# A change to a kernel

A Trainium2 kernel in Tile. Each change is traced through the code before it is run; then its result is given, and at the end why.

## The inputs

From the reference program:

~~~python
D_MODEL = 1024
BATCH = 1
SEQ = 1024
DEPTH = 2
DEC_BATCH = 1
DEC_SEQ = 64
PAST_LEN = 256
CHUNK = 64
N_MIXERS = 2
N_ATTN = (DEPTH + 1) // 2
N_HGRN = DEPTH // 2
N_HEADS = 16
N_KV = 4
HEAD_DIM = 64
GROUP = N_HEADS // N_KV
ROT_DIM = HEAD_DIM // 4
ROPE_THETA = 500000.0
WINDOW = 128
WIN_CHUNKS = WINDOW // CHUNK
Q_DIM = N_HEADS * HEAD_DIM
KV_DIM = N_KV * HEAD_DIM
HG_EXPAND = 128
HG_HEADS = D_MODEL // HG_EXPAND
HG_DK = HG_EXPAND
HG_DV = D_MODEL // HG_HEADS
HG_F = HG_HEADS * HG_DK
D_FF = 4 * D_MODEL
EPS = 1e-5
kernel_name = "hybrid_swa_sink_hgrn2_stream_step"
_drawn_inputs = setup_inputs
def setup_inputs(seed: int = 0) -> dict:
    key = jax.random.key(seed)
    ks = jax.random.split(key, 20)
    f32 = jnp.float32
    def nrm(k, shape, scale):
        return jax.random.normal(k, shape, f32) * scale
    cache_rows = min(WINDOW, PAST_LEN)
    return {
        "x_prompt": nrm(ks[0], (BATCH, SEQ, D_MODEL), 1.0),
        "x_sample": nrm(ks[1], (DEC_BATCH, DEC_SEQ, D_MODEL), 1.0),
        "cache_k": nrm(ks[2], (N_ATTN, DEC_BATCH, cache_rows, N_KV, HEAD_DIM), 1.0),
        "cache_v": nrm(ks[3], (N_ATTN, DEC_BATCH, cache_rows, N_KV, HEAD_DIM), 1.0),
        "state_s": nrm(ks[4], (N_HGRN, DEC_BATCH, HG_HEADS, HG_DK, HG_DV), 0.5),
        "mixer_norm": 1.0 + nrm(ks[5], (DEPTH, D_MODEL), 0.01),
        "mlp_norm": 1.0 + nrm(ks[6], (DEPTH, D_MODEL), 0.01),
        "attn_w_qkv": nrm(ks[7], (N_ATTN, D_MODEL, Q_DIM + 2 * KV_DIM), D_MODEL ** -0.5),
        "attn_w_o": nrm(ks[8], (N_ATTN, Q_DIM, D_MODEL), Q_DIM ** -0.5),
        "attn_sinks": nrm(ks[9], (N_ATTN, N_HEADS), 0.5),
        "hgrn_w_in": nrm(ks[10], (N_HGRN, D_MODEL, 2 * HG_F + 2 * D_MODEL), D_MODEL ** -0.5),
        "hgrn_lb": nrm(ks[11], (N_HGRN, HG_F), 1.0),
        "hgrn_out_norm": 1.0 + nrm(ks[12], (N_HGRN, HG_DV), 0.01),
        "hgrn_w_o": nrm(ks[13], (N_HGRN, D_MODEL, D_MODEL), D_MODEL ** -0.5),
        "mlp_w_up": nrm(ks[14], (DEPTH, D_MODEL, D_FF), D_MODEL ** -0.5),
        "mlp_w_down": nrm(ks[15], (DEPTH, D_FF, D_MODEL), D_FF ** -0.5),
        "final_norm": 1.0 + nrm(ks[16], (D_MODEL,), 0.01),
    }
def setup_inputs(seed=0):
    import zlib
    import numpy as np
    out = dict(_drawn_inputs(seed))
    spreads = {}
    factors = {'state_s': 7.595,
     'mixer_norm': 5.296,
     'mlp_norm': 4.599,
     'attn_sinks': 8.0,
     'hgrn_out_norm': 8.0,
     'final_norm': 5.687}
    for name, (base, spread) in spreads.items():
        noise = np.random.default_rng([zlib.crc32(name.encode()), seed]).standard_normal(out[name].shape)
        drawn = base * np.exp(spread * noise) if base else spread * noise
        out[name] = __import__('jax').numpy.asarray(drawn.astype(out[name].dtype))
    for name, factor in factors.items():
        out[name] = (out[name] * factor).astype(out[name].dtype)
    return out
~~~

## The kernel

This version passes the check below. Parts that the changes do not touch are left out, as marked.

~~~python
import math
from contextlib import ExitStack
import concourse.bass as bass
import concourse.tile as tile
from concourse import mybir
from concourse.masks import make_identity
F32 = mybir.dt.float32
F32R = mybir.dt.float32r
U8 = mybir.dt.uint8
BF16 = mybir.dt.bfloat16
AF = mybir.ActivationFunctionType
ALU = mybir.AluOpType
AX = mybir.AxisListType
PSUM = bass.MemoryType.PSUM
P = 128
D = 1024
KT = D // P
TP = 1024
TS = 64
T = TP + TS
CH64 = ((0, 384), (384, 384), (768, 320))
CH3 = ((0, 364), (364, 362), (726, 362))
CHF = ((0, 416), (416, 416), (832, 256))
NH = 16
NKV = 4
HD = 64
NF = 32
EPS = 1e-5
NLEV = 5
NA = 6
class Trunk:
    def __init__(self, ctx, tc, A, O):
        self.ctx, self.tc, self.nc, self.A, self.O = ctx, tc, tc.nc, A, O
        nc = self.nc
        self.cp = ctx.enter_context(tc.tile_pool(name="const", bufs=1))
        self.wp = ctx.enter_context(tc.tile_pool(name="weights", bufs=2))
        cp = self.cp
        nc.scalar.preload_act_table_set("natural_log_exp_and_others")
        self.mm = ctx.enter_context(tc.tile_pool(name="mm", bufs=3, space=PSUM))
        self.more, self.turn = None, 0
        self.queue = nc.sync
        self.xp = [None] * 4
        self.xh = [cp.tile([P, T], F32R, name=f"xh{k}") for k in range(KT)]
        self.xl = [cp.tile([P, T], F32R, name=f"xl{k}") for k in range(KT)]
        self.ident = cp.tile([P, P], F32, name="ident")
        self.ones = cp.tile([P, P], F32, name="ones")
        self.eps = cp.tile([P, 1], F32, name="eps")
        self.gains = cp.tile([P, 5, KT], F32, name="gains")
        nc.sync.dma_start(self.gains[:], A["gains"])
    def new_norm(self):
        self.due = {0, 1, 2}
        self.ss = self.rstd = self.cp.tile([P, T], F32, name="ss", tag="ss")
    def pair(self, p, dt=F32):
        return self.cp.tile([P, 2, T], dt, name=f"pair{p}", tag=f"pair{p}")
    def x(self, k):
        return self.xp[k // 2][:, k % 2, :]
    def consts(self):
        nc = self.nc
        make_identity(nc, self.ident[:])
        nc.vector.memset(self.ones[:], 1.0)
        nc.vector.memset(self.eps[:], EPS)
    def weight(self, src, n=8, into=None):
        nc = self.nc
        hi, lo = into or (self.wp.tile([P, 8, P], F32R, name=f"w{t}", tag=f"w{t}") for t in ("hi", "lo"))
        for a in range(0, n, 4):
            b = min(4, n - a)
            raw = self.wp.tile([P, 4, P], F32, name="raw", tag="raw", bufs=3)
            self.queue.dma_start(raw[:, :b, :], src[:, a:a + b, :])
            nc.scalar.copy(hi[:, a:a + b, :], raw[:, :b, :])
            nc.vector.tensor_sub(lo[:, a:a + b, :], raw[:, :b, :], hi[:, a:a + b, :].bitcast(F32))
        return [(hi[:, k, :], lo[:, k, :]) for k in range(n)]
    def product(self, w, ins, c, ps=None):
        nc = self.nc
        s, n = self.CH[c]
        ps = ps or self.bank()
        last = len(ins) - 1
        for i, ((wh, wl), (ih, il)) in enumerate(zip(w, ins)):
            nc.tensor.matmul(ps[:, :n], wh, ih[:, s:s + n], start=i == 0, stop=False)
            nc.tensor.matmul(ps[:, :n], wh, il[:, s:s + n], start=False, stop=False)
            nc.tensor.matmul(ps[:, :n], wl, ih[:, s:s + n], start=False, stop=i == last)
        return ps[:, :n], s, n
    def scaled(self, c):
        if c in self.due:
            self.due.remove(c)
            self.norm_scale(c)
    def bank(self):
        self.turn = (self.turn + 1) % 8
        pool = self.more if self.more and self.turn < 5 else self.mm
        return pool.tile([P, 512], F32, name="mm", tag="mm")
    def xin(self):
        return [(self.xh[k], self.xl[k]) for k in range(KT)]
    def scale_part(self, gi, k, c):
        nc = self.nc
        s, n = self.CH[c]
        x = self.x(k)[:, s:s + n]
        g = self.gains[:, gi, k:k + 1]
        nc.scalar.activation(self.xh[k][:, s:s + n], x, AF.Copy, scale=g)
        nc.vector.scalar_tensor_tensor(self.xl[k][:, s:s + n], x, g, self.xh[k][:, s:s + n].bitcast(F32),
                                       ALU.mult, ALU.subtract)
    def square_part(self, k, c, sq=None):
        nc = self.nc
        s, n = self.CH[c]
        x = self.x(k)[:, s:s + n]
        if k == 0:
            nc.scalar.activation(self.ss[:, s:s + n], x, AF.Square)
        else:
            sq = sq or self.small(n, k % 2)
            nc.scalar.activation(sq[:, :n], x, AF.Square)
            return nc.vector.tensor_add(self.ss[:, s:s + n], self.ss[:, s:s + n], sq[:, :n])
    def small(self, n, i):
        if n <= 8:
            return self.wp.tile([P, 8], F32, name="s", tag=f"s{i}", bufs=1)
        if n <= 384:
            return self.wp.tile([P, 384], F32, name="n", tag=f"n{i}", bufs=1)
        return self.big.tile([P, 512], F32, name="m", tag=f"m{i}", bufs=1)
    def inv_root(self, out, ps, n, dim):
        nc = self.nc
        v, y = self.small(n, 0), self.small(n, 1)
        nc.scalar.activation(out, ps, AF.Ln, bias=self.eps[:, 0:1], scale=1.0 / dim)
        nc.vector.tensor_scalar(v[:, :n], ps, 1.0 / dim, EPS, ALU.mult, ALU.add)
        nc.scalar.activation(out, out, AF.Exp, scale=-0.5)
        nc.scalar.activation(y[:, :n], out, AF.Square)
        nc.vector.tensor_mul(y[:, :n], y[:, :n], v[:, :n])
        nc.vector.tensor_scalar(y[:, :n], y[:, :n], -0.5, 1.5, ALU.mult, ALU.add)
        nc.vector.tensor_mul(out, out, y[:, :n])
    def norm_scale(self, c):
        nc = self.nc
        s, n = self.CH[c]
        ps = self.bank()
        nc.tensor.matmul(ps[:, :n], self.ones[:], self.ss[:, s:s + n], start=True, stop=True)
        self.inv_root(self.rstd[:, s:s + n], ps[:, :n], n, D)
    def split(self, k, c):
        nc = self.nc
        s, n = self.CH[c]
        nc.scalar.copy(self.xh[k][:, s:s + n], self.x(k)[:, s:s + n])
        nc.vector.tensor_sub(self.xl[k][:, s:s + n], self.x(k)[:, s:s + n], self.xh[k][:, s:s + n].bitcast(F32))
    def attention(self):
        nc, tc, A, O = self.nc, self.tc, self.A, self.O
        with ExitStack() as ctx:
            ap = ctx.enter_context(tc.tile_pool(name="attn", bufs=1))
            self.CH = CH64
            psA = ctx.enter_context(tc.tile_pool(name="psA", bufs=1, space=PSUM))
            self.xp = [self.pair(p) for p in range(4)]
            self.queue = nc.gpsimd
            wv = [self.weight(A["w_qkv"][0])]
            for c, (s, n) in enumerate(self.CH):
                for h in range(4):
                    nc.sync.dma_start(self.xp[h][:, :, s:s + n], A["x"][:, 2 * h:2 * h + 2, s:s + n])
                if c == 0:
                    wv.append(self.weight(A["w_qkv"][1]))
            self.consts()
            self.new_norm()
            vt = ap.tile([P, 2, T], F32, name="vt", tag="qs", bufs=2)
            ps = []
            for c in range(3):
                for k in range(KT):
                    self.scale_part(0, k, c)
                for t in range(2):
                    b = psA.tile([P, 512], F32, name="v", tag=("sc", "pt")[c - 1], bufs=2) if c else None
                    ps.append(self.product(wv[t], self.xin(), c, b)[0])
            for c in range(3):
                for k in range(KT):
                    self.square_part(k, c, k and ap.tile([P, 384], F32, name="sq", tag=f"t{k % 2}", bufs=3))
            for c, (s, n) in enumerate(self.CH):
                self.scaled(c)
                for t in range(2):
                    nc.vector.tensor_mul(vt[:, t, s:s + n], ps[2 * c + t], self.rstd[:, s:s + n])
            sink = ap.tile([P, 8], F32, name="sink")
            nsink = ap.tile([P, 8], F32, name="nsink")
            nc.sync.dma_start(sink[:], A["sinks"])
            nc.vector.tensor_scalar(nsink[:], sink[:], -1.0, None, ALU.mult)
            tab = self.pair(3)
            cr, sr = tab[:, 0, :], tab[:, 1, :]
            nc.sync.dma_start(tab[:], A["rope"])
            for c, (s, n) in enumerate(self.CH):
                nc.vector.tensor_mul(cr[:, s:s + n], cr[:, s:s + n], self.rstd[:, s:s + n])
                nc.vector.tensor_mul(sr[:, s:s + n], sr[:, s:s + n], self.rstd[:, s:s + n])
            vtok = ap.tile([P, 10, 256], F32, name="vtok")
            nc.vector.memset(vtok[0:64, 9, :], 0.0)
            nc.sync.dma_start(vtok[:, 8, :], A["cache_v"])
            ptts = self.cp.tile([P, T], F32, name="ptts", tag="ss")
            ptts = [ptts[:, 384 * u:384 * u + 384].rearrange("p (n t) -> p n t", t=P) for u in range(2)]
            pbuf = [ap.tile([P, 2, 384], F32, name=f"p{i}") for i in range(2)]
            vone = [ap.tile([P, 2, 64], F32, name=f"vone{i}") for i in range(3)]
            for t in pbuf + vone:
                nc.gpsimd.memset(t[:], 0.0)
            def values(t):
                nc.sync.dma_start(O["v"][t], vt[:, t, TP - 128:T])
                for b in range(0, 9, 4):
                    pt = psA.tile([P, 4, P], F32, name="pt", tag="pt", bufs=2)
                    if b < 8:
                        for i in range(4):
                            nc.tensor.transpose(pt[:, i, :], vt[:, t, (b + i) * P:(b + i + 1) * P], self.ident[:])
                        nc.scalar.copy(vtok[:, b:b + 4, t * P:(t + 1) * P], pt[:])
                    else:
                        nc.tensor.transpose(pt[:, 0, :], vt[:, t, T - P:T], self.ident[:])
                        nc.scalar.copy(vtok[64:, 9, t * P:(t + 1) * P], pt[64:, 0, :])
            kd = [ap.tile([P, 1216], F32, name=f"kd{g}") for g in range(NKV)]
            for g in range(NKV):
                nc.sync.dma_start(kd[g][:, T:], A["cache_k"][g])
            def rope(pa, pb, place):
                wa, wb = self.weight(A["w_qkv"][pa]), self.weight(A["w_qkv"][pb])
                for c in range(3):
                    ps, s, n = self.product(wa, self.xin(), c)
                    t0 = ap.tile([P, 384], F32, name="t0", tag="t0", bufs=3)[:, :n]
                    t1 = ap.tile([P, 384], F32, name="t1", tag="t1", bufs=3)[:, :n]
# ... lines 207 to 210 left out
                    for half, (u, tab_, op) in enumerate(((t0, sr, ALU.subtract), (t1, cr, ALU.add))):
                        t2 = ap.tile([P, 384], F32, name="t2", tag="t2", bufs=2)[:, :n]
# ... lines 213 to 216 left out
            def place_k(half, u, s, n):
                for j in range(NKV):
                    src = u[32 * j:32 * j + 32, :]
                    for r in (32 * half, 64 + 32 * half):
                        (nc.gpsimd if r < 64 else nc.sync).dma_start(kd[j][r:r + 32, s:s + n], src)
                if s + n == T:
                    nc.sync.dma_start(O["k"][half], u[:, TP - 128 - s:n])
            for i, _ in enumerate(rope(2, 3, place_k)):
                if i < 2:
                    values(i)
            def q_group(g, qs):
                qs.append(ap.tile([P, 17, 2, 64], F32, name="qs", tag="qs", bufs=2))
                def place_q(half, u, s, n):
                    for j in range(4):
                        src = u[32 * j:32 * j + 32, :].rearrange("p (c t) -> p c t", t=64)
                        r = 64 * (j // 2) + 32 * half
                        dst = qs[0][r:r + 32, s // 64:(s + n) // 64, j % 2, :]
                        (nc.gpsimd if g == 0 and r >= 64 else nc.sync).dma_start(dst, src)
                yield from rope(4 + 2 * g, 5 + 2 * g, place_q)
            def heads(g, qs):
                o = self.xp[g] = self.pair(g)
                def scores(m):
                    cs = (2 * m, 2 * m + 1) if m < 8 else (16,)
                    ni = len(cs)
                    if m < 8:
                        vo, dv = vone[m % 3], slice(g * 64, g * 64 + 64)
                        nc.gpsimd.tensor_copy(vo[:64, 0, :], vtok[:64, m, dv])
                        if m:
                            nc.gpsimd.tensor_copy(vo[64:, 1, :], vtok[64:, m - 1, dv])
                    nmax = ap.tile([P, 2, 2], F32, name="nmax", tag="nmax", bufs=3)
                    den = ap.tile([P, 2, 2], F32, name="den", tag="den", bufs=3)
                    es = ap.tile([P, 2, 2], F32, name="es", tag="es", bufs=3)
                    ps = [psA.tile([P, 2, 256], F32, name="sc", tag="sc", bufs=2) for u in range(2)]
                    sp = []
                    for i, c in enumerate(cs):
                        w0 = max(0, c - 2)
                        k0, kn = (TP, 192) if c == 16 else (w0 * 64, (c + 1 - w0) * 64)
                        off = 192 if c == 16 else 192 * (i + 1) - kn
                        for u in range(2):
                            r = slice(64 * u, 64 * u + 64)
                            st = qs[0][r, c, :, :].rearrange("p h t -> p (h t)")
                            nc.tensor.matmul(ps[u][:, i, :kn], st, kd[g][r, k0:k0 + kn], start=True, stop=True)
                        sp.append((kn, off))
                    for u in range(2):
                        if m == 0:
                            for i, (kn, _) in enumerate(sp):
                                nc.vector.reduce_max(nmax[:, u, i:i + 1], ps[u][:, i, :kn], axis=AX.X)
                        else:
                            nc.vector.reduce_max(nmax[:, u, :ni], ps[u][:, :ni, :192], axis=AX.X)
                    ns = nsink[:, 2 * g:2 * g + 2].unsqueeze(2).to_broadcast([P, 2, ni])
                    sk = sink[:, 2 * g:2 * g + 2].unsqueeze(2).to_broadcast([P, 2, ni])
                    nc.vector.scalar_tensor_tensor(nmax[:, :, :ni], nmax[:, :, :ni], -0.125, ns, ALU.mult, ALU.min)
                    nc.vector.tensor_add(es[:, :, :ni], nmax[:, :, :ni], sk)
                    pb = pbuf[m % 2]
                    for u in range(2):
                        for i, (kn, off) in enumerate(sp):
                            nc.scalar.activation(pb[:, u, off:off + kn], ps[u][:, i, :kn], AF.Exp,
                                                 bias=nmax[:, u, i:i + 1], scale=0.125,
                                                 accum_out=den[:, u, i:i + 1])
                    nc.scalar.activation(es[:, :, :ni], es[:, :, :ni], AF.Exp)
                    nc.vector.tensor_add(den[:, :, :ni], den[:, :, :ni], es[:, :, :ni])
                    nc.vector.reciprocal(den[:, :, :ni], den[:, :, :ni])
                    return m, cs, ni, 2 * ni, den, pb
                def values_(m, cs, ni, nu, den, pb):
                    kts = range(0 if 0 < m < 8 else 1, 3)
                    for u in range(2):
                        pt = psA.tile([P, 4, P], F32, name="pt", tag="pt", bufs=2)
                        for kt in kts:
                            nc.tensor.transpose(pt[:, kt, :], pb[:, u, kt * P:(kt + 1) * P], self.ident[:])
                        nc.scalar.copy(ptts[u][:, kts[0]:, :], pt[:, kts[0]:3, :])
                    po = psA.tile([P, 2, 2, 128], F32, name="po", tag="po")
                    dv = slice(g * 64, g * 64 + 64)
                    for u in range(2):
                        def term(kt, out, v, start, stop):
                            nc.tensor.matmul(out, ptts[u][:, kt, :], v, start=start, stop=stop)
                        if m == 0:
                            term(1, po[:, 0, u, :64], vone[0][:, 0, :], True, True)
                            term(2, po[:, 1, u, :64], vtok[:, 0, dv], True, True)
                        elif m < 8:
                            term(1, po[:, :, u, :64], vone[m % 3][:], True, False)
                            term(0, po[:, 0, u, :64], vtok[:, m - 1, dv], False, False)
                            term(2, po[:, 1, u, :64], vtok[:, m, dv], False, True)
                        else:
                            term(1, po[:, 0, u, :64], vtok[:, 9, dv], True, False)
                            term(2, po[:, 0, u, :64], vtok[:, 8, dv], False, True)
                    ob = ap.tile([P, 4, 64], F32, name="ob", tag="ob")
                    nc.vector.tensor_tensor(ob[:, :nu, :].rearrange("p (i u) d -> p i u d", u=2), po[:, :ni, :, :64],
                                            den[:, :, :ni].rearrange("p u i -> p i u").unsqueeze(3)
                                            .to_broadcast([P, ni, 2, 64]), ALU.mult)
                    pq = psA.tile([P, 4, 128], F32, name="pq", tag="po")
                    for i in range(ni):
                        nc.tensor.transpose(pq[:, i, :], ob[:, 2 * i:2 * i + 2, :].rearrange("p u d -> p (u d)"),
                                            self.ident[:])
                    for e in range(2):
                        t0 = cs[0] * 64
                        dst = o[:, e, t0:t0 + 64 * ni].rearrange("p (c t) -> p c t", t=64)
                        nc.scalar.copy(dst, pq[:, :ni, e * 64:e * 64 + 64])
                nxt = scores(0)
                for m in range(9):
                    cur, nxt = nxt, scores(m + 1) if m < 8 else None
                    yield
                    values_(*cur)
                    yield
            def drain(g):
                for _ in g:
                    pass
            def mixed(main, fill, num):
                acc = 0.0
                for _ in main:
                    acc += num
                    while acc >= 1.0:
                        acc -= 1.0
                        next(fill, None)
                drain(fill)
            qs = [[] for _ in range(NKV)]
            drain(q_group(0, qs[0]))
            for g in range(3):
# ... lines 334 to 336 left out
            mixed(heads(3, qs[3]), out, 12 / 18)
            self.queue = nc.sync
    def mix_out(self, wa, wb, res, gi):
        nc = self.nc
        def take(p):
            for k in (2 * p, 2 * p + 1):
                for c in range(3):
                    self.split(k, c)
            self.xp[p] = self.pair(p)
            nc.sync.dma_start(self.xp[p][:], res[:, 2 * p:2 * p + 2, :])
        def acc(w, ins, d, c):
            ps, s, n = self.product(w, ins, c)
            nc.vector.tensor_add(self.x(d)[:, s:s + n], self.x(d)[:, s:s + n], ps)
# ... lines 350 to 377 left out
                    self.square_part(k - 1, c)
    def recurrence(self):
        nc, tc, A, O = self.nc, self.tc, self.A, self.O
        with ExitStack() as ctx:
            hp = ctx.enter_context(tc.tile_pool(name="hgrn", bufs=1))
            self.CH = CH64
            pb = ctx.enter_context(tc.tile_pool(name="psB", bufs=4, space=PSUM))
            def bank(shape):
                return pb.tile(shape, F32, name="pb", tag="pb")
            lb = hp.tile([P, 8], F32, name="lb")
            om = hp.tile([P, 8], F32, name="om")
            on = hp.tile([P, 1], F32, name="on")
            masks = hp.tile([P, 512], U8, name="masks")
            reset = hp.tile([P, T], BF16, name="reset")
            mf = hp.tile([P, 512], F32, name="mf", tag="tmp", bufs=2)
            nc.sync.dma_start(mf[:], A["masks"])
            nc.vector.tensor_copy(masks[:], mf[:])
            mlev = [masks[:, 64 * i:64 * i + 64] for i in range(NLEV + 1)]
            mdiag = masks[:, 384:]
            nc.sync.dma_start(on[:], A["out_norm"])
            nc.sync.dma_start(lb[:], A["lb"])
            nc.vector.memset(reset[:], 1.0)
            nc.vector.memset(reset[:].rearrange("p (c t) -> p c t", t=64)[:, :, 0:1], 0.0)
            nc.vector.tensor_sub(om[:], lb[:], lb[:])
            nc.scalar.activation(om[:], om[:], AF.Exp)
            nc.vector.reciprocal(lb[:], om[:])
            nc.vector.tensor_mul(lb[:], lb[:], om[:])
            nc.vector.tensor_sub(lb[:], lb[:], lb[:])
            nc.vector.tensor_scalar(om[:], lb[:], -1.0, 1.0, ALU.mult, ALU.add)
            sct = [hp.tile([P, 9, P], F32, name=f"sct{i}") for i in range(1)]
            for t in sct:
                nc.gpsimd.memset(t[:], 0.0)
            for p in range(4):
                nc.sync.dma_start(self.xd[:, 2 * p:2 * p + 2, :], self.xp[p][:])
                self.xp[p] = None
            def sig(out, z, sign):
                nc.scalar.activation(out, z, AF.Exp, scale=-sign)
                nc.scalar.activation(out, out, AF.Ln, bias=1.0)
                nc.scalar.activation(out, out, AF.Exp, scale=-1.0)
            def proj(piece):
                w = self.weight(A["w_in"][piece])
                z = hp.tile([P, T], F32, name="z", tag="z", bufs=3)
                for c in range(3):
                    ps, s, n = self.product(w, self.xin(), c)
                    self.scaled(c)
                    nc.vector.tensor_mul(z[:, s:s + n], ps, self.rstd[:, s:s + n])
                return z
            def tmp():
                return hp.tile([P, T], F32, name="tmp", tag="tmp", bufs=2)
            def gates(h):
                r = {}
                z = proj(8 + h)
                r["f"] = f = hp.tile([P, T], F32, name="f", tag="f")
                bk = self.pair(3) if h % 2 else hp.tile([P, 2, T], F32, name="bk", tag="bk")
                r["b"], r["kk"] = b, kk = bk[:, 0, :], bk[:, 1, :]
                o_, l_ = om[:, h:h + 1], lb[:, h:h + 1]
                sig(f[:], z[:], 1.0)
                nc.vector.tensor_scalar(f[:], f[:], o_, l_, ALU.mult, ALU.add)
                t = tmp()
                nc.scalar.activation(t[:], f[:], AF.Ln)
                nc.vector.tensor_tensor_scan(b, reset[:], t[:], 0.0, ALU.mult, ALU.add)
                sig(kk, z[:], -1.0)
                nc.vector.tensor_scalar(kk, kk, o_, None, ALU.mult)
                z = proj(h)
                r["q"] = q = hp.tile([P, 9, 192], F32, name="q", tag="q", bufs=2)
# ... lines 443 to 451 left out
                r["v"] = v = hp.tile([P, 9, P], F32, name="v", tag="v", bufs=2)
                for b0 in range(0, 9, 4):
                    pt = pb.tile([P, 4, P], F32, name="pv", tag="pv", bufs=1)
# ... lines 455 to 467 left out
            def mix(h, r):
# ... lines 469 to 523 left out
                eb = hp.tile([P, 17], F32, name="eb", tag="eb", bufs=2)
# ... lines 525 to 546 left out
                kt = hp.tile([P, 9, P], F32, name="kt", tag="kt", bufs=1)
                for b0 in range(0, 9, 4):
# ... lines 549 to 553 left out
                    else:
                        nc.tensor.transpose(pt[:64, 0, :], kd[:, TP:], self.ident[:])
                        nc.scalar.copy(kt[:64, 8, :], pt[:64, 0, :])
                st = hp.tile([P, 11, P], F32, name="st", tag="st", bufs=1)
                nc.sync.dma_start(st[:, 8, :], A["state"][:, h, :])
                for b0 in range(0, 9, 4):
                    pt = bank([P, 4, P])
                    for i in range(4 if b0 < 8 else 1):
                        n = b0 + i
                        rows = slice(0, P) if n < 8 else slice(0, 64)
                        nc.tensor.matmul(pt[:, i, :], kt[rows, n, :], v[rows, n, :], start=True, stop=True)
                    for i in range(4 if b0 < 8 else 1):
                        n = b0 + i
                        if n == 0:
                            nc.scalar.copy(st[:, 1, :], pt[:, 0, :])
                        else:
                            dst = {7: 9, 8: 10}.get(n, n + 1)
                            e = eb[:, 2 * n:2 * n + 1]
                            nc.vector.scalar_tensor_tensor(st[:, dst, :], st[:, n, :], e, pt[:, i, :], ALU.mult, ALU.add)
                nc.sync.dma_start(O["s"][h], st[:, 9:11, :])
                return sc, v, q, st, g
            def tail(h, sc, v, q, st, g):
                p = h // 2
                if h % 2 == 0:
                    self.xp[p] = self.pair(p) if h < 6 else hp.tile([P, 2, T], F32, name="o", tag="bk")
                ov = self.x(h)
                for b0 in range(0, 9, 3):
                    po = bank([P, 3, P])
                    q2 = hp.tile([P, 3], F32, name="hss", tag="hss", bufs=2)
                    rows = P if b0 < 6 else 64
                    if b0 == 6:
                        nc.vector.memset(q2[64:, 2:3], 1.0)
                    for i in range(3):
                        n = b0 + i
                        cn = P if n < 8 else 64
                        r_ = slice(0, cn)
                        nc.tensor.matmul(po[r_, i, :], sc[r_, n, :cn], v[r_, n, :], start=True, stop=n == 0)
                        if n:
                            nc.tensor.matmul(po[r_, i, :], q[:, n, :cn], st[:, n, :],
                                             start=False, stop=True)
                        sq = self.wp.tile([P, 384], F32, name="hsq", tag="n1", bufs=1)[:, :P]
                        nc.scalar.activation(sq[r_, :], po[r_, i, :], AF.Square, accum_out=q2[r_, i:i + 1])
                    rs = hp.tile([P, 3], F32, name="hrs", tag="hrs", bufs=2)
                    self.inv_root(rs[:], q2[:], 3, P)
                    on_ = self.wp.tile([P, 384], F32, name="hon", tag="n0", bufs=1).rearrange("p (n t) -> p n t", t=P)
                    pt = po
                    for i in range(3):
                        n = b0 + i
                        cn = P if n < 8 else 64
                        r_ = slice(0, cn)
                        nc.scalar.activation(on_[r_, i, :], po[r_, i, :], AF.Copy, scale=rs[r_, i:i + 1])
                        nc.tensor.transpose(pt[:, i, :cn], on_[r_, i, :], self.ident[r_, :cn])
                    w = min(384, T - b0 * P)
                    c = slice(b0 * P, b0 * P + w)
                    nc.vector.tensor_mul(ov[:, c], pt[:].rearrange("p n t -> p (n t)")[:, :w], g[:, c])
            for h in range(8):
                r = gates(h)
                tail(h, *mix(h, r))
            for _ in self.mix_out(A["hw_oa"], A["hw_ob"], self.xd, 3):
                pass
    def mlp(self, layer, final):
        nc, tc, A = self.nc, self.tc, self.A
        with ExitStack() as ctx:
            hp = ctx.enter_context(tc.tile_pool(name="mlp", bufs=1))
            self.more, self.turn = ctx.enter_context(tc.tile_pool(name=f"mm{layer}", bufs=5, space=PSUM)), -1
            ctx.callback(setattr, self, "more", None)
            self.CH = CH3
            def up(t):
                w = self.weight(A["w_up"][layer, t])
                r = hp.tile([P, T], F32, name="r", tag="r", bufs=2)
                hh = hp.tile([P, T], F32R, name="hh", tag="hh", bufs=6)
                hl = hp.tile([P, T], F32R, name="hl", tag="hl", bufs=6)
                for c in range(3):
                    ps, s, n = self.product(w, self.xin(), c)
                    y = r[:, s:s + n]
                    self.scaled(c)
                    nc.vector.scalar_tensor_tensor(y, ps, 0.0, self.rstd[:, s:s + n], ALU.max, ALU.mult)
                    nc.scalar.activation(y, y, AF.Square)
                    nc.scalar.copy(hh[:, s:s + n], y)
                    nc.vector.tensor_sub(hl[:, s:s + n], y, hh[:, s:s + n].bitcast(F32))
                return hh, hl
            def down(j, hs, last):
                def acc(w, d, c):
                    ps, s, n = self.product(w, hs, c)
                    nc.vector.tensor_add(self.x(d)[:, s:s + n], self.x(d)[:, s:s + n], ps)
                def normed(c, ks):
                    s, n = self.CH[c]
                    for k in ks:
                        y = hp.tile([P, 416], F32, name="y", tag="y", bufs=6)
                        nc.vector.scalar_tensor_tensor(y[:, :n], self.x(k)[:, s:s + n], self.gains[:, 4, k:k + 1],
                                                       self.rstd[:, s:s + n], ALU.mult, ALU.mult)
                        nc.sync.dma_start(self.O["y"][:, k, s:s + n], y[:, :n])
                if last:
                    self.new_norm()
                def part(dp):
                    return self.weight(A["w_down"][layer, j, dp])
                if last and final:
                    self.CH, self.big = CHF, hp
                    ws = [self.weight(A["w_down"][layer, j, dp],
                                      into=[t[dp][:, :D].rearrange("p (n t) -> p n t", t=P) for t in (self.xh, self.xl)])
                          for dp in range(4)]
                    for c in range(3):
                        s, n = self.CH[c]
                        for dp in range(4):
                            w = ws[dp]
                            for e in range(2):
                                d = 2 * dp + e
                                acc(w[4 * e:4 * e + 4], d, c)
                                done = self.square_part(d, c)
                        self.scaled(c)
                        normed(c, (range(KT), range(3), ())[c])
                    with tc.issue_after(done.ins):
                        normed(1, range(3, KT))
                        normed(2, range(KT))
                    return
                for dp in range(4):
                    w = part(dp)
# ... lines 671 to 690 left out
    def run(self):
        self.attention()
        self.mlp(0, False)
        self.recurrence()
        self.mlp(1, True)
_PERM = list(range(0, 8)) + list(range(16, 40)) + list(range(8, 16)) + list(range(40, 64))
def _masks():
    import numpy as np
    m = np.zeros((P, 512), np.float32)
    s = np.arange(P)
    for lev in range(NLEV + 1):
        h = 32 >> lev
        for c in range(64):
            seg = c // h
            m[:, lev * 64 + c] = (s // (2 * h) == seg) & (s % (2 * h) < h)
    m[:, 384:] = np.eye(P)
    return m
def _rope():
    import numpy as np
    pos = np.concatenate([np.arange(TP), 256 + np.arange(TS)]).astype(np.float32)
    inv = (500000.0 ** (-(np.arange(8, dtype=np.float64) * 2.0) / 16.0)).astype(np.float32)
    ang = (pos[:, None] * inv[None, :]).astype(np.float32).astype(np.float64)
    c = np.ones((32, T), np.float32)
    s = np.zeros((32, T), np.float32)
    c[:8] = np.cos(ang).T
    s[:8] = np.sin(ang).T
    return np.stack([np.tile(c, (4, 1)), np.tile(s, (4, 1))], axis=1)
def _pieces(w, cols):
    import numpy as np
    w = w[:, cols]
    k, n = w.shape
    return np.ascontiguousarray(w.reshape(k // P, P, n // P, P).transpose(2, 1, 0, 3))
def _wo(w):
    import numpy as np
    p = w.reshape(KT, P, KT, P).transpose(2, 1, 0, 3)
    b = p[:NA, :, 6:, :].transpose(1, 0, 2, 3).reshape(P, 2 * NA, P)
    return np.ascontiguousarray(p), np.ascontiguousarray(b)
# ... lines 728 to 761 left out
OUTS = {"y": (P, KT, T), "k": (2, P, 192), "v": (2, P, 192), "s": (8, P, 2, P), "tail": (2, 64, 256)}
# ... lines 763 to 775 left out
def build(tc, A, O, xd):
    nc = tc.nc
    with ExitStack() as ctx:
        t = Trunk(ctx, tc, A, O)
        t.xd = xd
        t.nc.gpsimd.dma_start(O["tail"], A["tail"])
        t.run()
def kernel(**inputs):
# ... lines 784 to 788 left out
    A = {k: nc.dram_tensor("in_" + k, a.shape, mybir.dt.from_np(a.dtype), kind="ExternalInput").ap()
         for k, a in arrays.items()}
    O = {k: nc.dram_tensor("out_" + k, s, F32, kind="ExternalOutput").ap() for k, s in OUTS.items()}
    xd = nc.dram_tensor("x_keep", (P, KT, T), F32, kind="Internal").ap()
# ... lines 793 to 797 left out
~~~

## The check

Each version is built for the chip and then run in the instruction-level simulator with its race detector on. The run must end, and the outputs must be finite and agree with the reference within bounds. A version can fail by a data race, a semaphore race, a deadlock, NaN or inf, wrong values, a read of memory that it has not written, or a refusal by the build. The simulator fills memory that was never written with NaN and refuses most reads of bytes that still belong to an earlier tile. Tile gives a tile its slot at its first write; tiles of one tag take their slots in the order in which the code first writes them, while other ready work may be reordered; a deadlock over slots is found when the kernel is built.

## Change 1, to the kernel above

~~~diff
--- before.py
+++ after.py
@@ -36,8 +36,8 @@
         self.wp = ctx.enter_context(tc.tile_pool(name="weights", bufs=2))
         cp = self.cp
         nc.scalar.preload_act_table_set("natural_log_exp_and_others")
-        self.mm = ctx.enter_context(tc.tile_pool(name="mm", bufs=3, space=PSUM))
-        self.more, self.turn = None, 0
+        self.mm = ctx.enter_context(tc.tile_pool(name="mm", bufs=2, space=PSUM))
+        self.more, self.turn, self.extra = None, 0, 0
         self.queue = nc.sync
         self.xp = [None] * 4
         self.xh = [cp.tile([P, T], F32R, name=f"xh{k}") for k in range(KT)]
@@ -79,13 +79,16 @@
             nc.tensor.matmul(ps[:, :n], wh, il[:, s:s + n], start=False, stop=False)
             nc.tensor.matmul(ps[:, :n], wl, ih[:, s:s + n], start=False, stop=i == last)
         return ps[:, :n], s, n
-    def scaled(self, c):
+    def scaled(self, c, ps=None):
         if c in self.due:
             self.due.remove(c)
-            self.norm_scale(c)
+            self.norm_scale(c, ps)
+    def add_banks(self, ctx, name, n):
+        self.more, self.turn, self.extra = ctx.enter_context(self.tc.tile_pool(name=name, bufs=n, space=PSUM)), -1, n
+        ctx.callback(setattr, self, "extra", 0)
     def bank(self):
-        self.turn = (self.turn + 1) % 8
-        pool = self.more if self.more and self.turn < 5 else self.mm
+        self.turn = (self.turn + 1) % (2 + self.extra)
+        pool = self.more if self.turn < self.extra else self.mm
         return pool.tile([P, 512], F32, name="mm", tag="mm")
     def xin(self):
         return [(self.xh[k], self.xl[k]) for k in range(KT)]
@@ -123,10 +126,10 @@
         nc.vector.tensor_mul(y[:, :n], y[:, :n], v[:, :n])
         nc.vector.tensor_scalar(y[:, :n], y[:, :n], -0.5, 1.5, ALU.mult, ALU.add)
         nc.vector.tensor_mul(out, out, y[:, :n])
-    def norm_scale(self, c):
+    def norm_scale(self, c, ps=None):
         nc = self.nc
         s, n = self.CH[c]
-        ps = self.bank()
+        ps = ps or self.bank()
         nc.tensor.matmul(ps[:, :n], self.ones[:], self.ss[:, s:s + n], start=True, stop=True)
         self.inv_root(self.rstd[:, s:s + n], ps[:, :n], n, D)
     def split(self, k, c):
@@ -156,13 +159,13 @@
                 for k in range(KT):
                     self.scale_part(0, k, c)
                 for t in range(2):
-                    b = psA.tile([P, 512], F32, name="v", tag=("sc", "pt")[c - 1], bufs=2) if c else None
+                    b = psA.tile([P, 512], F32, name="v", tag="sc", bufs=4) if c else None
                     ps.append(self.product(wv[t], self.xin(), c, b)[0])
             for c in range(3):
                 for k in range(KT):
                     self.square_part(k, c, k and ap.tile([P, 384], F32, name="sq", tag=f"t{k % 2}", bufs=3))
             for c, (s, n) in enumerate(self.CH):
-                self.scaled(c)
+                self.scaled(c, psA.tile([P, 512], F32, name="n", tag="pt", bufs=1))
                 for t in range(2):
                     nc.vector.tensor_mul(vt[:, t, s:s + n], ps[2 * c + t], self.rstd[:, s:s + n])
             sink = ap.tile([P, 8], F32, name="sink")
@@ -175,26 +178,27 @@
             for c, (s, n) in enumerate(self.CH):
                 nc.vector.tensor_mul(cr[:, s:s + n], cr[:, s:s + n], self.rstd[:, s:s + n])
                 nc.vector.tensor_mul(sr[:, s:s + n], sr[:, s:s + n], self.rstd[:, s:s + n])
-            vtok = ap.tile([P, 10, 256], F32, name="vtok")
-            nc.vector.memset(vtok[0:64, 9, :], 0.0)
-            nc.sync.dma_start(vtok[:, 8, :], A["cache_v"])
+            vtok = ap.tile([P, 10, NKV, 65], F32, name="vtok")
+            nc.vector.memset(vtok[:, :, :, 64:], 1.0)
+            nc.vector.memset(vtok[0:64, 9, :, :], 0.0)
+            nc.sync.dma_start(vtok[:, 8, :, :64], A["cache_v"].rearrange("p (g d) -> p g d", d=64))
             ptts = self.cp.tile([P, T], F32, name="ptts", tag="ss")
             ptts = [ptts[:, 384 * u:384 * u + 384].rearrange("p (n t) -> p n t", t=P) for u in range(2)]
             pbuf = [ap.tile([P, 2, 384], F32, name=f"p{i}") for i in range(2)]
-            vone = [ap.tile([P, 2, 64], F32, name=f"vone{i}") for i in range(3)]
+            vone = [ap.tile([P, 2, 65], F32, name=f"vone{i}") for i in range(3)]
             for t in pbuf + vone:
                 nc.gpsimd.memset(t[:], 0.0)
             def values(t):
                 nc.sync.dma_start(O["v"][t], vt[:, t, TP - 128:T])
                 for b in range(0, 9, 4):
-                    pt = psA.tile([P, 4, P], F32, name="pt", tag="pt", bufs=2)
+                    pt = psA.tile([P, 4, P], F32, name="pt", tag="pt", bufs=1)
                     if b < 8:
                         for i in range(4):
                             nc.tensor.transpose(pt[:, i, :], vt[:, t, (b + i) * P:(b + i + 1) * P], self.ident[:])
-                        nc.scalar.copy(vtok[:, b:b + 4, t * P:(t + 1) * P], pt[:])
+                        nc.scalar.copy(vtok[:, b:b + 4, 2 * t:2 * t + 2, :64], pt[:].rearrange("p b (h d) -> p b h d", d=64))
                     else:
                         nc.tensor.transpose(pt[:, 0, :], vt[:, t, T - P:T], self.ident[:])
-                        nc.scalar.copy(vtok[64:, 9, t * P:(t + 1) * P], pt[64:, 0, :])
+                        nc.scalar.copy(vtok[64:, 9, 2 * t:2 * t + 2, :64], pt[64:, 0, :].rearrange("p (h d) -> p h d", d=64))
             kd = [ap.tile([P, 1216], F32, name=f"kd{g}") for g in range(NKV)]
             for g in range(NKV):
                 nc.sync.dma_start(kd[g][:, T:], A["cache_k"][g])
@@ -239,14 +243,13 @@
                     cs = (2 * m, 2 * m + 1) if m < 8 else (16,)
                     ni = len(cs)
                     if m < 8:
-                        vo, dv = vone[m % 3], slice(g * 64, g * 64 + 64)
-                        nc.gpsimd.tensor_copy(vo[:64, 0, :], vtok[:64, m, dv])
+                        vo = vone[m % 3]
+                        nc.gpsimd.tensor_copy(vo[:64, 0, :], vtok[:64, m, g, :])
                         if m:
-                            nc.gpsimd.tensor_copy(vo[64:, 1, :], vtok[64:, m - 1, dv])
+                            nc.gpsimd.tensor_copy(vo[64:, 1, :], vtok[64:, m - 1, g, :])
                     nmax = ap.tile([P, 2, 2], F32, name="nmax", tag="nmax", bufs=3)
-                    den = ap.tile([P, 2, 2], F32, name="den", tag="den", bufs=3)
                     es = ap.tile([P, 2, 2], F32, name="es", tag="es", bufs=3)
-                    ps = [psA.tile([P, 2, 256], F32, name="sc", tag="sc", bufs=2) for u in range(2)]
+                    ps = [psA.tile([P, 2, 256], F32, name="sc", tag="sc", bufs=4) for u in range(2)]
                     sp = []
                     for i, c in enumerate(cs):
                         w0 = max(0, c - 2)
@@ -271,38 +274,38 @@
                     for u in range(2):
                         for i, (kn, off) in enumerate(sp):
                             nc.scalar.activation(pb[:, u, off:off + kn], ps[u][:, i, :kn], AF.Exp,
-                                                 bias=nmax[:, u, i:i + 1], scale=0.125,
-                                                 accum_out=den[:, u, i:i + 1])
+                                                 bias=nmax[:, u, i:i + 1], scale=0.125)
                     nc.scalar.activation(es[:, :, :ni], es[:, :, :ni], AF.Exp)
-                    nc.vector.tensor_add(den[:, :, :ni], den[:, :, :ni], es[:, :, :ni])
-                    nc.vector.reciprocal(den[:, :, :ni], den[:, :, :ni])
-                    return m, cs, ni, 2 * ni, den, pb
-                def values_(m, cs, ni, nu, den, pb):
+                    return m, cs, ni, 2 * ni, es, pb
+                def values_(m, cs, ni, nu, es, pb):
                     kts = range(0 if 0 < m < 8 else 1, 3)
                     for u in range(2):
-                        pt = psA.tile([P, 4, P], F32, name="pt", tag="pt", bufs=2)
+                        pt = psA.tile([P, 4, P], F32, name="pt", tag="pt", bufs=1)
                         for kt in kts:
                             nc.tensor.transpose(pt[:, kt, :], pb[:, u, kt * P:(kt + 1) * P], self.ident[:])
                         nc.scalar.copy(ptts[u][:, kts[0]:, :], pt[:, kts[0]:3, :])
                     po = psA.tile([P, 2, 2, 128], F32, name="po", tag="po")
-                    dv = slice(g * 64, g * 64 + 64)
                     for u in range(2):
                         def term(kt, out, v, start, stop):
                             nc.tensor.matmul(out, ptts[u][:, kt, :], v, start=start, stop=stop)
                         if m == 0:
-                            term(1, po[:, 0, u, :64], vone[0][:, 0, :], True, True)
-                            term(2, po[:, 1, u, :64], vtok[:, 0, dv], True, True)
+                            term(1, po[:, 0, u, :65], vone[0][:, 0, :], True, True)
+                            term(2, po[:, 1, u, :65], vtok[:, 0, g, :], True, True)
                         elif m < 8:
-                            term(1, po[:, :, u, :64], vone[m % 3][:], True, False)
-                            term(0, po[:, 0, u, :64], vtok[:, m - 1, dv], False, False)
-                            term(2, po[:, 1, u, :64], vtok[:, m, dv], False, True)
+                            term(1, po[:, :, u, :65], vone[m % 3][:], True, False)
+                            term(0, po[:, 0, u, :65], vtok[:, m - 1, g, :], False, False)
+                            term(2, po[:, 1, u, :65], vtok[:, m, g, :], False, True)
                         else:
-                            term(1, po[:, 0, u, :64], vtok[:, 9, dv], True, False)
-                            term(2, po[:, 0, u, :64], vtok[:, 8, dv], False, True)
+                            term(1, po[:, 0, u, :65], vtok[:, 9, g, :], True, False)
+                            term(2, po[:, 0, u, :65], vtok[:, 8, g, :], False, True)
+                    den = ap.tile([P, 2, 2], F32, name="den", tag="den", bufs=2)
+                    dn = den[:, :ni, :]
+                    nc.vector.tensor_tensor(dn.unsqueeze(3), po[:, :ni, :, 64:65],
+                                            es[:, :, :ni].rearrange("p u i -> p i u").unsqueeze(3), ALU.add)
+                    nc.vector.reciprocal(dn, dn)
                     ob = ap.tile([P, 4, 64], F32, name="ob", tag="ob")
                     nc.vector.tensor_tensor(ob[:, :nu, :].rearrange("p (i u) d -> p i u d", u=2), po[:, :ni, :, :64],
-                                            den[:, :, :ni].rearrange("p u i -> p i u").unsqueeze(3)
-                                            .to_broadcast([P, ni, 2, 64]), ALU.mult)
+                                            dn.unsqueeze(3).to_broadcast([P, ni, 2, 64]), ALU.mult)
                     pq = psA.tile([P, 4, 128], F32, name="pq", tag="po")
                     for i in range(ni):
                         nc.tensor.transpose(pq[:, i, :], ob[:, 2 * i:2 * i + 2, :].rearrange("p u d -> p (u d)"),
@@ -381,6 +384,7 @@
         with ExitStack() as ctx:
             hp = ctx.enter_context(tc.tile_pool(name="hgrn", bufs=1))
             self.CH = CH64
+            self.add_banks(ctx, "mmB", 1)
             pb = ctx.enter_context(tc.tile_pool(name="psB", bufs=4, space=PSUM))
             def bank(shape):
                 return pb.tile(shape, F32, name="pb", tag="pb")
@@ -615,8 +619,7 @@
         nc, tc, A = self.nc, self.tc, self.A
         with ExitStack() as ctx:
             hp = ctx.enter_context(tc.tile_pool(name="mlp", bufs=1))
-            self.more, self.turn = ctx.enter_context(tc.tile_pool(name=f"mm{layer}", bufs=5, space=PSUM)), -1
-            ctx.callback(setattr, self, "more", None)
+            self.add_banks(ctx, f"mm{layer}", 6)
             self.CH = CH3
             def up(t):
                 w = self.weight(A["w_up"][layer, t])
~~~

### Trace

1. Hunks in order.
 - `__init__`: `mm` goes from 3 to 2 PSUM banks; `self.extra` is added.
 - `scaled`, `add_banks`, `bank`: an optional `ps`; a helper that opens an extra pool; the rotation becomes modulo `2 + extra`.
 - `norm_scale`: takes `ps`.
 - First projection in `attention`: the `v` tiles for c=1,2 all go to tag `sc` (bufs 4); the norm tile goes to tag `pt` (bufs 1).
 - `vtok` becomes [P,10,4,65] with a ones column, `vone` becomes [P,2,65], and the copies in `values` are re-indexed.
 - `scores`: `vone` copies are 65 wide, `den` and `accum_out` are gone, `sc` has 4 bufs, `es` is returned.
 - `values_`: `pt` has 1 buf, `term` outputs are 65 wide, `den` is built from `po` column 64.
 - `recurrence` adds pool `mmB` (1 bank); `mlp` adds a pool of 6.

2. PSUM banks per phase. Attention: `mm` 2 + `sc` 4 + `pt` 1 + `po` 1 = 8. Recurrence: `mm` 2 + `mmB` 1 + `pb` 4 + `pv` 1 = 8. MLP: 2 + 6 = 8. Each tile is at most 2 KiB: `[P,2,2,128]` and `[P,4,128]` are 512 fp32 words. The PSUM page's eight banks are filled exactly in every phase.

3. Rotation in `bank()`. In attention `extra` is 0, so turn runs 1,0,1,0 and `self.turn < 0` is false, giving `self.mm`; `self.more` being None is never touched. In the MLP turn starts at -1: 0..5 take `more`, 6 and 7 take `mm`. In the recurrence turn 0 takes `mmB`, 1 and 2 take `mm`. On exit the callback sets `extra` to 0 before the pool closes, so the closed pool left in `self.more` cannot be chosen. A turn of up to 7 left by the MLP is overwritten by -1 in the next `add_banks`.

4. Can the first projection starve for slots? c=0 holds both `mm` slots (`ps[0]`, `ps[1]`). c=1 and c=2 hold the four `sc` slots. The norm tile must come from elsewhere, or it would wait on `ps[0]`, whose reader needs `rstd`. It does: `self.scaled(c, psA.tile([P, 512], F32, name="n", tag="pt", bufs=1))`. The slot is written by the ones matmul, read by `inv_root`'s Ln and `tensor_scalar`, then freed for c=1. All three c are in `due`, set by `new_norm()`, so each tile is really written. Rope's first bank waits only for the `vt` multiply of c=0, which is earlier code. No cycle.

5. Two banks against product plus norm. In recurrence `proj`, the product holds one bank and the norm takes the next turn: (0,1), (2,0), (1,2) are always different slots, so neither waits on the other. In the MLP, neighbours among eight are different too. In attention, `acc` in `mix_out` reads its bank immediately. Lines 207-210 and 350-377 are left out, so how many banks they hold at once is not shown.

6. `pt` at 1 buf. In `values_`, u=0 writes `pt`, `nc.scalar.copy(ptts[u]...)` reads it, then u=1 may write. Each holder is freed by a copy that needs nothing later. `po` then `pq` share one slot: `pq`'s transposes need `ob`, and `ob` needs `po` and `den`, all earlier. The new `den` reads of `po` also come before `pq`. Order is complete.

7. `vtok` contents. `memset(vtok[:, :, :, 64:], 1.0)` sets the ones column of all ten blocks; `memset(vtok[0:64, 9, :, :], 0.0)` then clears the top half of block 9, its column 64 included. The cache DMA fills `[:, 8, :, :64]`. `values(t)` fills blocks 0..7 at heads 2t, 2t+1. Old column `t*128 + h*64 + d` equals `g*64 + d` with g = 2t+h, so the head mapping holds. `vtok[64:, 9, ...]` gets values and keeps its ones. Every byte has a writer.

8. Does column 64 reproduce the removed `accum_out` sum? m=0: i=0 has kn=64, off=128, so keys sit in kt1 rows 0..63. `vone[0][:, 0, :]` has 1.0 in rows 0..63 and 0 in rows 64..127; the sum is the 64 keys. i=1 has kn=128, off=256, all of kt2, with `vtok[:, 0, g, :]`: 128 ones. Good.

9. m=3: i=0 occupies columns 0..191, i=1 occupies 192..383. kt1 rows 0..63 belong to i=0 and rows 64..127 to i=1. `vone[0][:64, 0]` has ones for i=0, `vone[0][64:, 1]` ones for i=1, and the opposite halves stay zero from the gpsimd memset, since only those two halves are ever copied. i=0 adds kt0 (128) to 64 = 192 keys; i=1 adds kt2 likewise. Good. For g=1, m=0, `vone[0]` carries an old `[64:, 1]`, but only `[:, 0, :]` is read.

10. m=8: off=192, kn=192. kt1 rows 0..63 hold old finite probabilities in `pbuf[0]`, multiplied by zero in all 65 columns of block 9. Rows 64..127 are the new keys and kt2 is the cache: 192 keys. Equal to the old sum.

11. Accumulation bits. By the PSUM page, a first matmul clears the bits of the whole bank and quadrants. For u=0 the start is followed by its own two accumulations before u=1 starts, so clearing u=0's bits afterwards harms nothing. `term(1, po[:, :, u, :65], ...)` sets bits for both i at exactly columns 0..64 of each 128-wide slot, so the later terms accumulate on column 64. Widths of 65 and 130 are within 512 and the operands are F32 with 4-byte alignment.

12. `den` operands. Output `[P,ni,2,1]`; `po[:, :ni, :, 64:65]` is `[P,ni,2,1]` in (i,u) order; `es` is stored (u,i) and rearranged to (i,u). Only one input is in PSUM and VectorE may read it. The reciprocal is in place and exact overlap. `den` is now (i,u), so the broadcast without a rearrange matches `ob`. At ni=1 the unused half is not read. The denominator is at least about 1: `nmax` is the min of both negated maxima, so the exponentials or the sink term reach 1. No division by zero.

13. Lifetime of `es`: written in `scores(m+1)` while `es(m)` still waits in `values_(m)`; two live against bufs 3. `den` is live in one `values_` only.

14. Engine legality: gpsimd copies are SBUF to SBUF; ScalarE copies read PSUM with three free dims `[4,2,64]`; the DMA destination steps partitions only in dim 0. SBUF growth is 160 bytes for `vtok` and 24 before padding for `vone`, less a `den` slot. The printed attention and constant tiles come to about 204,200 bytes against about 212,992, with `mix_out`'s own tiles unseen.

15. Forecast. No failing step was found. The riskiest new access is the `po[:, :ni, :, 64:65]` read, closed by the 65-wide terms plus the ones column of `memset(vtok[:, :, :, 64:], 1.0)`. What remains is unseen bank use in rope and `mix_out` with two banks. The version is expected to pass.

Verdict before the run: it passes the check (chance of passing: 88 in 100).

### Result

The version passed the check. It also gave the right result on a Trainium2 chip.

## Why change 1 passed

A near version deadlocked:

~~~text
DeadlockException: Deadlock detected!
Tile mm_401 (needed by I-402, InstMatmult from kernel.py::133) is waiting for a slot of tag 'mm' (without tag= or offset=, a tile's tag is its name) of pool 'mm' (bufs=2); all of that tag's slots are held by mm_153, mm_178.
Tile whi_758 (needed by I-762, InstTensorCopy from kernel.py::69) is waiting for a slot of tag 'whi' (without tag= or offset=, a tile's tag is its name) of pool 'weights' (bufs=2); all of that tag's slots are held by whi_475, whi_485.
[cut]
~~~

From that version to this one:

~~~diff
--- before.py
+++ after.py
@@ -80,8 +80,8 @@
             nc.tensor.matmul(ps[:, :n], wl, ih[:, s:s + n], start=False, stop=i == last)
         return ps[:, :n], s, n
-    def scaled(self, c):
+    def scaled(self, c, ps=None):
         if c in self.due:
             self.due.remove(c)
-            self.norm_scale(c)
+            self.norm_scale(c, ps)
     def add_banks(self, ctx, name, n):
         self.more, self.turn, self.extra = ctx.enter_context(self.tc.tile_pool(name=name, bufs=n, space=PSUM)), -1, n
@@ -127,8 +127,8 @@
         nc.vector.tensor_scalar(y[:, :n], y[:, :n], -0.5, 1.5, ALU.mult, ALU.add)
         nc.vector.tensor_mul(out, out, y[:, :n])
-    def norm_scale(self, c):
+    def norm_scale(self, c, ps=None):
         nc = self.nc
         s, n = self.CH[c]
-        ps = self.bank()
+        ps = ps or self.bank()
         nc.tensor.matmul(ps[:, :n], self.ones[:], self.ss[:, s:s + n], start=True, stop=True)
         self.inv_root(self.rstd[:, s:s + n], ps[:, :n], n, D)
@@ -166,5 +166,5 @@
                     self.square_part(k, c, k and ap.tile([P, 384], F32, name="sq", tag=f"t{k % 2}", bufs=3))
             for c, (s, n) in enumerate(self.CH):
-                self.scaled(c)
+                self.scaled(c, psA.tile([P, 512], F32, name="n", tag="pt", bufs=1))
                 for t in range(2):
                     nc.vector.tensor_mul(vt[:, t, s:s + n], ps[2 * c + t], self.rstd[:, s:s + n])
~~~

The easiest place to break is the first norm in `attention`. `mm` now has two slots. The c=0 products take both through `self.bank()`, and they are released only by `nc.vector.tensor_mul(vt[:, t, s:s + n], ps[2 * c + t], self.rstd[:, s:s + n])`, which needs `rstd` of that chunk. The ones matmul that leads to `rstd` needs a bank of its own.

In the near version it came from `self.bank()`, with `extra` 0 again from `mm`. The message shows this: `mm_401`, needed by matmul I-402, waits for tag `mm` (bufs=2), held by `mm_153` and `mm_178`, likely the two c=0 products. Their reader waits for the waiter, so the cycle closes; the `whi_758` wait is likely downstream of it.

The passing version hands over `psA.tile([P, 512], F32, name="n", tag="pt", bufs=1)`. The c=1 and c=2 products sit in the four `sc` slots, so `pt` is free, and `inv_root` releases it for the next chunk. The rule, that a slot returns only after its tile's last reader, comes from the message and Tile's slot allocation. The kernel before the change had three `mm` slots, one left for the norm.

The trace in hindsight. The forecast was right; step 4 decided it, naming the exact cycle and its closing line. Step 14 is right on the growth: three `vone` tiles each growing from 512 to 520 bytes give 24 before padding, `vtok` grows by 160 (10240 to 10400), and `den` goes from three slots to two. The net after padding is not worked out there. Its total of "about 204,200 bytes" is shown without a sum. Step 5 rested on left-out lines of rope and `mix_out`, and step 14 on unseen tiles; the result settles that they build.

To carry over. When a PSUM pool shrinks, count the tiles held while waiting for a value, and check that the matmul producing that value draws its bank from a slot those tiles do not hold.
